# A change to a kernel

A Trainium2 kernel in Tile. Each change is traced through the code before it is run; then its result is given, and at the end why.

## The inputs

From the reference program:

~~~python
D_MODEL = 1024
BATCH = 1
SEQ = 512
DEPTH = 2
CHUNK = 64
N_A_LAYERS = DEPTH // 2
N_B_LAYERS = DEPTH - N_A_LAYERS
MLA_HEADS = 8
Q_LORA = 384
KV_LORA = 256
NOPE_DIM = 128
ROPE_DIM = 64
V_DIM = 128
ROPE_THETA = 10000.0
Q_BLOCK = 128
B_HEADS = 16
B_HEAD_DIM = 64
LEFT_CHUNKS = 8
BAND = (LEFT_CHUNKS + 1) * CHUNK
MAX_REL = 256
REL_TABLE = MAX_REL + CHUNK
D_FF = -(-8 * D_MODEL // (3 * 256)) * 256
EPS = 1e-6
DEPTH_2 = 1
N_HEADS = 8
HEAD_DIM = 64
N_KV_GROUPS = 2
HEADS_PER_GROUP = N_HEADS // N_KV_GROUPS
ATTN_WIDTH = N_HEADS * HEAD_DIM
KV_WIDTH = N_KV_GROUPS * HEAD_DIM
CMP_BLOCK = 32
CMP_STRIDE = 16
CMP_HIDDEN = 128
SEL_BLOCK = 64
SEL_TOP = 16
WINDOW = 512
Q_CHUNK = 64
FORCE_BONUS = 1.0e4
NEG_INF = -1.0e30
CONV_CH = 512
CONV_WIDTH = 31
FFN_DIM = 2816
FFN_CONV_WIDTH = 3
NORM_EPS = 1e-6
IN_SIZES = (ATTN_WIDTH, KV_WIDTH, KV_WIDTH, KV_WIDTH, KV_WIDTH, KV_WIDTH, KV_WIDTH,
            3 * N_HEADS, 2 * CONV_CH, 2 * D_MODEL)
N_IN = sum(IN_SIZES)
def setup_inputs(seed=0):
    out = dict(first_inputs(seed))
    for name, value in second_inputs(seed + 1).items():
        if name != "x":
            out[name + "_2"] = value
    return out
def setup_inputs(seed=0):
    import zlib
    import numpy as np
    out = dict(_drawn_inputs(seed))
    spreads = {}
    factors = {'norm1_g_2': 4.783,
     'cmp_pe_k_2': 8.0,
     'cmp_pe_v_2': 7.585,
     'cmp_k_w1_2': 5.377,
     'cmp_k_w2_2': 5.47,
     'conv_dw_b_2': 8.0,
     'conv_ln_g_2': 5.845,
     'conv_ln_b_2': 22.098,
     'norm2_g_2': 2.827,
     'ffn_dw_b_2': 7.447}
    for name, (base, spread) in spreads.items():
        noise = np.random.default_rng([zlib.crc32(name.encode()), seed]).standard_normal(out[name].shape)
        drawn = base * np.exp(spread * noise) if base else spread * noise
        out[name] = __import__('jax').numpy.asarray(drawn.astype(out[name].dtype))
    for name, factor in factors.items():
        out[name] = (out[name] * factor).astype(out[name].dtype)
    return out
~~~

## The kernel

This version passes the check below.

~~~python
import math
from contextlib import ExitStack
import concourse.bass as bass
import concourse.tile as tile
from concourse import mybir
from concourse.masks import make_identity
F32 = mybir.dt.float32
F32R = mybir.dt.float32r
I32 = mybir.dt.int32
AF = mybir.ActivationFunctionType
ALU = mybir.AluOpType
AX = mybir.AxisListType
PSUM = bass.MemoryType.PSUM
P = 128
S = 512
D = 1024
NT = S // P
NK = D // P
FF = 2816
NF = FF // P
EPS = 1e-6
NEG = -1.0e30
MLA_H, Q_LORA, KV_LORA, NOPE, ROPE, VD = 8, 384, 256, 128, 64, 128
B_H, HD = 16, 64
N_H, G, J = 8, 2, 4
NCMP = 32
CONV_CH, CONV_W = 512, 31
PAD = CONV_W - 1
class Net:
    def __init__(self, ctx, tc, A, out):
        self.tc, self.nc, self.A, self.out = tc, tc.nc, A, out
        pool = lambda name, **k: ctx.enter_context(tc.tile_pool(name=name, **k))
        self.const = pool("const", bufs=1)
        self.wp = pool("wp", bufs=1)
        self.xp = pool("xp", bufs=1)
        self.scrp = pool("scrp", bufs=1)
        self.smallp = pool("smallp", bufs=8)
        self.psp = pool("psp", bufs=1, space=PSUM)
        self.n = 0
        nc = self.nc
        self.ident = self.const.tile([P, P], F32, name="ident")
        make_identity(nc, self.ident)
        self.nhalf = self.const.tile([P, 1], F32, name="nhalf")
        nc.gpsimd.memset(self.nhalf, -0.5)
        self.X = [self.xp.tile([P, D], F32, name=f"X{t}") for t in range(NT)]
        self.xH = self.xL = None
    def nm(self, s):
        self.n += 1
        return f"{s}_{self.n}"
    def ps(self, tag):
        bufs = {"a": 3, "s": 2, "t": 2, "o": 1}[tag]
        return self.psp.tile([P, 512], F32, tag=tag, bufs=bufs, name=self.nm("ps" + tag))
    def scr(self, cols=512, dtype=F32):
        return self.scrp.tile([P, 512], dtype, tag="scr", bufs=6, name=self.nm("scr"))[:, :cols]
    def small(self, cols=1):
        return self.smallp.tile([P, 4], F32, tag="sm", bufs=24, name=self.nm("sm"))[:, :cols]
    def gain(self, src, cols=D):
        t = self.scrp.tile([P, D], F32, tag="gain", bufs=2, name=self.nm("gain"))
        self.nc.sync.dma_start(t[:, :cols], src.to_broadcast([P, cols]))
        return t
    def split(self, H, L, src, scale=None):
        if scale is not None:
            self.nc.scalar.activation(H, src, AF.Copy, scale=scale)
            self.nc.vector.scalar_tensor_tensor(L, src, scale, H.bitcast(F32), op0=ALU.mult, op1=ALU.subtract)
            return
        self.nc.scalar.copy(H, src)
        self.nc.vector.tensor_sub(L, src, H.bitcast(F32))
    def wload(self, src, shape, gains=None):
        nc = self.nc
        a, b = shape
        n = a * b
        raw = self.wp.tile([P, 1024], F32, tag="raw", bufs=2, name=self.nm("raw"))
        H = self.wp.tile([P, 1024], F32R, tag="wH", bufs=5, name=self.nm("wH"))
        L = self.wp.tile([P, 1024], F32R, tag="wL", bufs=5, name=self.nm("wL"))
        view = lambda t: t[:, :n].rearrange("p (a b) -> p a b", a=a)
        raw3, H3, L3 = view(raw), view(H), view(L)
        nc.sync.dma_start(raw3, src)
        if gains is None:
            self.split(H[:, :n], L[:, :n], raw[:, :n])
        else:
            for i in range(a):
                g = gains[:, i:i + 1]
                nc.scalar.activation(H3[:, i], raw3[:, i], AF.Copy, scale=g)
                nc.vector.scalar_tensor_tensor(
                    L3[:, i], raw3[:, i], g, H3[:, i].bitcast(F32), op0=ALU.mult, op1=ALU.subtract)
        return H3, L3
    def mm3(self, ps, sH, sL, mH, mL, first, last):
        nc = self.nc
        nc.tensor.matmul(ps, sH, mH, start=first, stop=False)
        nc.tensor.matmul(ps, sH, mL, start=False, stop=False)
        nc.tensor.matmul(ps, sL, mH, start=False, stop=last)
    def projT(self, items, nk, xH, xL, segs=((0, S),)):
        for lo, hi in segs:
            for ps, wH, wL in items:
                for k in range(nk):
                    self.mm3(ps[:, lo:hi], wH(k), wL(k), xH(k)[:, lo:hi], xL(k)[:, lo:hi], k == 0, k == nk - 1)
    def rstd(self, ms, more=0.0):
        r = self.small()
        self.nc.gpsimd.tensor_scalar(r, ms, more, EPS, op0=ALU.add, op1=ALU.add)
        self.nc.gpsimd.tensor_tensor(r, r, self.nhalf, op=ALU.pow)
        return r
    def new_xT(self):
        self.xH = self.xp.tile([P, NK, S], F32R, tag="xH", name=self.nm("xH"))
        self.xL = self.xp.tile([P, NK, S], F32R, tag="xL", name=self.nm("xL"))
    def xh(self, k):
        return self.xH[:, k]
    def xl(self, k):
        return self.xL[:, k]
    def prenorm(self, t, g):
        nc = self.nc
        tok = slice(t * P, (t + 1) * P)
        ms = self.small(2)
        for h in range(2):
            nc.scalar.activation(self.scr(), self.X[t][:, h * 512:(h + 1) * 512], AF.Square,
                                 scale=1.0 / 32, accum_out=ms[:, h:h + 1])
        r = self.rstd(ms[:, 0:1], ms[:, 1:2])
        for h in range(2):
            xn = self.scr()
            xs = self.X[t][:, h * 512:(h + 1) * 512]
            if g is None:
                nc.vector.tensor_scalar(xn, xs, r, None, op0=ALU.mult)
            else:
                nc.vector.scalar_tensor_tensor(xn, xs, r, g[:, h * 512:(h + 1) * 512], op0=ALU.mult, op1=ALU.mult)
            ps = self.ps("s")
            for k in range(4):
                nc.tensor.transpose(ps[:, k * P:(k + 1) * P], xn[:, k * P:(k + 1) * P], self.ident)
            ps4 = ps.rearrange("p (k c) -> p k c", k=4)
            self.split(self.xH[:, 4 * h:4 * h + 4, tok], self.xL[:, 4 * h:4 * h + 4, tok], ps4)
    def down(self, nk, sH, sL, src, on_half, on_done):
        nch = nk // 2
        tail = 3
        acc = [[self.ps(x) for x in ("s", "s", "t", "o")], None]
        def block(h, c, H, L, t):
            tok = slice(t * P, (t + 1) * P)
            for i in range(2):
                k = 2 * c + i
                ps = acc[h][t]
                self.nc.tensor.matmul(ps, sH(k)[:, tok], H[:, i], start=k == 0, stop=False)
                self.nc.tensor.matmul(ps, sH(k)[:, tok], L[:, i], start=False, stop=False)
                self.nc.tensor.matmul(ps, sL(k)[:, tok], H[:, i], start=False, stop=k == nk - 1)
        for c in range(nch):
            w = self.wload(src(0, c), (2, 512))
            for t in range(NT):
                block(0, c, *w, t)
        for t in range(NT):
            on_half(t, acc[0][t])
        acc[1] = [self.ps(x) for x in ("a", "a", "a", "t")]
        for c in range(nch - tail):
            w = self.wload(src(1, c), (2, 512))
            for t in range(NT):
                block(1, c, *w, t)
        ws = [self.wload(src(1, c), (2, 512)) for c in range(nch - tail, nch)]
        for t in range(NT):
            for i, w in enumerate(ws):
                block(1, nch - tail + i, *w, t)
            on_done(t, acc[0][t], acc[1][t])
    def down_norm(self, nk, sH, sL, src, post_g, then):
        nc = self.nc
        ms = [self.small(2) for t in range(NT)]
        post_g = self.gain(post_g)
        then = then()
        def sq(t, ps, i):
            nc.scalar.activation(self.scr(), ps, AF.Square, scale=1.0 / 32, accum_out=ms[t][:, i:i + 1])
        def done(t, p0, p1):
            sq(t, p1, 1)
            r = self.rstd(ms[t][:, 0:1], ms[t][:, 1:2])
            for h, ps in enumerate((p0, p1)):
                c = slice(h * 512, (h + 1) * 512)
                y = self.scr()
                nc.vector.scalar_tensor_tensor(y, ps, r, post_g[:, c], op0=ALU.mult, op1=ALU.mult)
                nc.gpsimd.tensor_tensor(self.X[t][:, c], self.X[t][:, c], y, op=ALU.add)
            then(t)
        self.down(nk, sH, sL, src, lambda t, ps: sq(t, ps, 0), done)
    def down_add(self, nk, sH, sL, src, then):
        nc = self.nc
        then = then()
        def half(t, ps, h=0):
            c = slice(h * 512, (h + 1) * 512)
            nc.vector.tensor_add(self.X[t][:, c], self.X[t][:, c], ps)
        def done(t, p0, p1):
            half(t, p1, 1)
            then(t)
        self.down(nk, sH, sL, src, half, done)
    def ffn(self, wa, wb, wd, fin, conv=None):
        nc = self.nc
        with self.tc.tile_pool(name=self.nm("ffn"), bufs=1) as fp:
            fH = fp.tile([P, NF, S], F32R, name=self.nm("fH"))
            fL = fp.tile([P, NF, S], F32R, name=self.nm("fL"))
            def finish(f, pa, pb):
                if conv is None:
                    s = self.scr()
                    nc.scalar.activation(s, pa, AF.Silu)
                    o = self.scr()
                    nc.vector.tensor_mul(o, s, pb)
                else:
                    us = []
                    for ps, c in ((pa, f), (pb, NF + f)):
                        u = self.scr()
                        nc.scalar.activation(u, ps, AF.Identity, scale=conv[:, c, 2:3], bias=conv[:, c, 3:4])
                        for d in (1, 2):
                            nc.vector.scalar_tensor_tensor(
                                u[:, d:], ps[:, :S - d], conv[:, c, 2 - d:3 - d], u[:, d:], op0=ALU.mult, op1=ALU.add)
                        us.append(u)
                    nc.scalar.activation(us[0], us[0], AF.Silu)
                    o = us[0]
                    nc.vector.tensor_mul(o, us[0], us[1])
                self.split(fH[:, f], fL[:, f], o)
            f = 0
            while f < NF:
                n = 2 if f == 0 else 1
                items, segs = [], ((0, 256), (256, 512)) if f == 0 else ((0, S),)
                for g in range(f, f + n):
                    for w in (wa, wb):
                        H, L = self.wload(w(g), (NK, P))
                        items.append((self.ps("t" if len(items) == 3 else "a"),
                                      lambda k, H=H: H[:, k], lambda k, L=L: L[:, k]))
                self.projT(items, NK, self.xh, self.xl, segs)
                for g in range(n):
                    finish(f + g, items[2 * g][0], items[2 * g + 1][0])
                f += n
            fin(NF, lambda k: fH[:, k], lambda k: fL[:, k], wd)
    def softmax_pv(self, ap, scores, bias, gate, pv, first, last):
        nc = self.nc
        mn, sm, rc = self.small(NT), self.small(NT), self.small(NT)
        s = []
        for i in range(NT):
            n = (i + 1) * P
            c = slice(i, i + 1)
            ps = self.ps("s")[:, :n]
            scores(i, ps)
            si = ap.tile([P, n], F32, tag=f"s{i}", bufs=2, name=self.nm("s"))
            nc.vector.tensor_tensor_reduce(si, ps, bias[:, S - n:], op0=ALU.add, op1=ALU.min, scale=1.0,
                                           scalar=-NEG, accum_out=mn[:, c])
            nc.scalar.activation(si, si, AF.Exp, scale=-1.0, bias=mn[:, c], accum_out=sm[:, c])
            nc.vector.reciprocal(rc[:, c], sm[:, c])
            if gate is None:
                nc.vector.tensor_scalar(si, si, rc[:, c], None, op0=ALU.mult)
            elif i == NT - 1:
                nc.vector.tensor_mul(rc[:, c], rc[:, c], gate(i))
                nc.scalar.activation(si, si, AF.Copy, scale=rc[:, c])
            else:
                nc.vector.tensor_scalar(si, si, rc[:, c], gate(i), op0=ALU.mult, op1=ALU.mult)
            s.append(si)
        for j in range(NT):
            n = S - j * P
            pt = self.ps("t")[:, :n]
            for i in range(j, NT):
                nc.tensor.transpose(pt[:, (i - j) * P:(i - j + 1) * P], s[i][:, j * P:(j + 1) * P], self.ident)
            pH = ap.tile([P, n], F32R, tag=f"pH{j}", name=self.nm("pH"))
            pL = ap.tile([P, n], F32R, tag=f"pL{j}", name=self.nm("pL"))
            self.split(pH, pL, pt)
            pv(j, pH, pL, j * P, first and j == 0, last and j == NT - 1)
    def stack_q(self, ap, ps, half, scale=1.0, bufs=4):
        nc = self.nc
        q = ap.tile([P, S], F32R, tag="qs", bufs=bufs, name=self.nm("qs"))
        r = slice(64 * half, 64 * half + 64)
        o = slice(64 - 64 * half, 128 - 64 * half)
        nc.scalar.activation(q[r], ps[r], AF.Copy, scale=scale)
        nc.vector.scalar_tensor_tensor(q[o], ps[r], scale, q[r].bitcast(F32), op0=ALU.mult, op1=ALU.subtract)
        return q
    def stack_k(self, ap, ps, half, bufs, dma=True):
        nc = self.nc
        kA = ap.tile([P, S], F32R, tag="kA", bufs=bufs, name=self.nm("kA"))
        kB = ap.tile([P, S], F32R, tag="kB", bufs=bufs, name=self.nm("kB"))
        r = slice(64 * half, 64 * half + 64)
        o = slice(64 - 64 * half, 128 - 64 * half)
        nc.scalar.copy(kA[r], ps[r])
        nc.vector.tensor_sub(kB[r], ps[r], kA[r].bitcast(F32))
        if dma:
            nc.gpsimd.dma_start(kA[o], kA[r])
            nc.gpsimd.dma_start(kB[o], kB[r])
        else:
            nc.scalar.copy(kA[o], ps[r])
            nc.vector.tensor_sub(kB[o], ps[r], kA[r].bitcast(F32))
        return kA, kB
    def scores64(self, q, kA, kB):
        nc = self.nc
        def f(i, ps):
            n = (i + 1) * P
            qi = q[:, i * P:(i + 1) * P]
            nc.tensor.matmul(ps, qi, kA[:, :n], start=True, stop=False)
            nc.tensor.matmul(ps, qi, kB[:, :n], start=False, stop=True)
        return f
    def pv64(self, po, v):
        nc = self.nc
        def f(j, pH, pL, lo, first, last):
            nc.tensor.matmul(po[:, lo:], v(j), pH, start=first, stop=False)
            nc.tensor.matmul(po[:, lo:], v(j), pL, start=False, stop=last)
        return f
    def merge64(self, po, o, half):
        nc = self.nc
        r = slice(64 * half, 64 * half + 64)
        x = slice(64 - 64 * half, 128 - 64 * half)
        nc.scalar.copy(o[r], po[x])
        return nc.vector.tensor_add(o[r], o[r], po[r])
    def rope_tables(self, ap):
        nc, A = self.nc, self.A
        n = NT * 32
        pos_i = ap.tile([P, NT], I32, name="pos_i")
        nc.sync.dma_start(pos_i, A["positions"])
        pos = ap.tile([P, NT], F32, name="pos")
        nc.vector.tensor_copy(pos, pos_i)
        inv = ap.tile([P, 32], F32, name="inv")
        nc.sync.dma_start(inv, A["inv_freq"].to_broadcast([P, 32]))
        ang = self.scr(n)
        for t in range(NT):
            nc.vector.tensor_scalar(ang[:, t * 32:(t + 1) * 32], inv, pos[:, t:t + 1], None, op0=ALU.mult)
        MAGIC = 12582912.0
        INV2PI = 1.0 / (2.0 * math.pi)
        C = (6.28125, 0.0019340515136718750, 2.0 * math.pi - 6.28125 - 0.0019340515136718750)
        res = []
        for name, quarter in (("cos", 0.25), ("sin", 0.0)):
            k = self.scr(n)
            r = ap.tile([P, n], F32, name="r" + name)
            nc.vector.tensor_scalar(k, ang, INV2PI, quarter, op0=ALU.mult, op1=ALU.add)
            nc.vector.tensor_scalar(k, k, MAGIC, None, op0=ALU.add)
            nc.vector.tensor_scalar(k, k, MAGIC, None, op0=ALU.subtract)
            nc.vector.scalar_tensor_tensor(r, k, -C[0], ang, op0=ALU.mult, op1=ALU.add)
            for c in C[1:]:
                nc.vector.scalar_tensor_tensor(r, k, -c, r, op0=ALU.mult, op1=ALU.add)
            if quarter:
                nc.vector.tensor_scalar(r, r, math.pi / 2, None, op0=ALU.add)
            nc.vector.tensor_scalar(r, r, -3.1415925, 3.1415925, op0=ALU.max, op1=ALU.min)
            nc.scalar.activation(r, r, AF.Sin)
            res.append(r.rearrange("p (t f) -> p t f", t=NT))
        return res
    def rope(self, dst, src, cos, sin, h):
        nc = self.nc
        bc = lambda a: a.unsqueeze(1).to_broadcast([P, h, 32])
        t1, t2 = src[:, :, 0:32], src[:, :, 32:64]
        m = self.scr(2 * h * 32).rearrange("p (s h f) -> p s h f", s=2, h=h)
        nc.vector.tensor_mul(dst[:, :, 0:32], t1, bc(cos))
        nc.vector.tensor_mul(dst[:, :, 32:64], t2, bc(cos))
        nc.vector.tensor_mul(m[:, 0], t2, bc(sin))
        nc.vector.tensor_mul(m[:, 1], t1, bc(sin))
        nc.vector.tensor_sub(dst[:, :, 0:32], dst[:, :, 0:32], m[:, 0])
        nc.vector.tensor_add(dst[:, :, 32:64], dst[:, :, 32:64], m[:, 1])
    def mla(self, post_g, then):
        nc, A = self.nc, self.A
        scale = -(NOPE + ROPE) ** -0.5
        with self.tc.tile_pool(name="mla", bufs=1) as ap:
            cos, sin = self.rope_tables(ap)
            gqkv = self.gain(A["mla_g"], Q_LORA + KV_LORA)
            mask = self.scrp.tile([P, D], F32, tag="gain", bufs=2, name="cmask")[:, :S]
            nc.gpsimd.memset(mask, 0.0)
            nc.gpsimd.memset(mask[0:64, S - 64:], -NEG)
            NC = 6
            cH = ap.tile([P, NC, S], F32R, name="cH")
            cL = ap.tile([P, NC, S], F32R, name="cL")
            w1 = [self.wload(A["mla_wa1"][c], (2, 512)) for c in range(4)]
            pa = []
            for t in range(NT):
                tok = slice(t * P, (t + 1) * P)
                p = self.ps("aaao"[t])
                for k in range(NK):
                    H, L = w1[k // 2]
                    self.mm3(p, self.xh(k)[:, tok], self.xl(k)[:, tok], H[:, k % 2], L[:, k % 2], k == 0, k == NK - 1)
                pa.append(p)
            w2 = [self.wload(A["mla_wa2"][c], (4, 192)) for c in range(2)]
            for t in range(NT):
                tok = slice(t * P, (t + 1) * P)
                p1, p2 = pa[t], self.ps("s")
                for k in range(NK):
                    H, L = w2[k // 4]
                    self.mm3(p2[:, :192], self.xh(k)[:, tok], self.xl(k)[:, tok], H[:, k % 4], L[:, k % 4],
                             k == 0, k == NK - 1)
                ms = self.small(4)
                j = self.scr()
                nc.scalar.activation(j[:, :384], p1[:, :384], AF.Square, scale=Q_LORA ** -0.5, accum_out=ms[:, 0:1])
                nc.scalar.activation(j[:, 384:512], p1[:, 384:], AF.Square, scale=1 / 16, accum_out=ms[:, 1:2])
                nc.scalar.activation(j[:, 0:128], p2[:, :128], AF.Square, scale=1 / 16, accum_out=ms[:, 2:3])
                rq, rk = self.rstd(ms[:, 0:1]), self.rstd(ms[:, 1:2], ms[:, 2:3])
                n1, n2 = self.scr(), self.scr(256)
                nc.vector.scalar_tensor_tensor(n1[:, :384], p1[:, :384], rq, gqkv[:, :384], op0=ALU.mult, op1=ALU.mult)
                nc.vector.scalar_tensor_tensor(n1[:, 384:], p1[:, 384:], rk, gqkv[:, 384:512], op0=ALU.mult, op1=ALU.mult)
                nc.vector.scalar_tensor_tensor(n2[:, :128], p2[:, :128], rk, gqkv[:, 512:640], op0=ALU.mult, op1=ALU.mult)
                kr = n2[:, 128:].rearrange("p (h f) -> p h f", h=2)
                self.rope(kr[:, 0:1], p2[:, 128:192].unsqueeze(1), cos[:, t], sin[:, t], 1)
                nc.vector.tensor_copy(kr[:, 1:2], kr[:, 0:1])
                for n, src, lo in ((4, n1, 0), (2, n2, 4)):
                    ps = self.ps("t")
                    for b in range(n):
                        nc.tensor.transpose(ps[:, b * P:(b + 1) * P], src[:, b * P:(b + 1) * P], self.ident)
                    self.split(cH[:, lo:lo + n, tok], cL[:, lo:lo + n, tok],
                               ps[:, :n * P].rearrange("p (b c) -> p b c", b=n))
            kA, kB = cH[:, 5], cL[:, 5]
            qr = ap.tile([P, MLA_H, S], F32R, name="qr")
            wr = [self.wload(A["mla_wqr"][:, 0:2], (2, 512)), self.wload(A["mla_wqr"][:, 2:3], (1, 512))]
            for t in range(NT):
                tok = slice(t * P, (t + 1) * P)
                p = self.ps("a")
                for k in range(3):
                    H, L = wr[k // 2]
                    self.mm3(p, cH[:, k, tok], cL[:, k, tok], H[:, k % 2], L[:, k % 2], k == 0, k == 2)
                rot = self.scr()
                self.rope(rot.rearrange("p (h f) -> p h f", h=8), p.rearrange("p (h f) -> p h f", h=8),
                          cos[:, t], sin[:, t], 8)
                ps = self.ps("t")
                for b in range(4):
                    nc.tensor.transpose(ps[:, b * P:(b + 1) * P], rot[:, b * P:(b + 1) * P], self.ident)
                ps4 = ps.rearrange("p (b c) -> p b c", b=4)
                for half in range(2):
                    r = slice(64 * half, 64 * half + 64)
                    o = slice(64 - 64 * half, 128 - 64 * half)
                    nc.scalar.activation(qr[r, half::2, tok], ps4[r], AF.Copy, scale=scale)
                    nc.vector.scalar_tensor_tensor(qr[o, half::2, tok], ps4[r], scale,
                                                   qr[r, half::2, tok].bitcast(F32), op0=ALU.mult, op1=ALU.subtract)
            self.new_xT()
            oH, oL = self.xH, self.xL
            for hp in range(MLA_H // 2):
                wq = self.wload(A["mla_wqn"][hp], (3, 256))
                wkv = self.wload(A["mla_wkv"][hp], (2, 512))
                qn, kn = [], []
                for e in range(2):
                    for w, nk, base, off, lst, tag in ((wq, 3, 0, e * 128, qn, "qn"), (wkv, 2, 3, e * 256, kn, "kn")):
                        p = self.ps("a")
                        self.projT([(p, lambda k: w[0][:, k, off:off + P], lambda k: w[1][:, k, off:off + P])], nk,
                                   lambda k: cH[:, base + k], lambda k: cL[:, base + k])
                        H = ap.tile([P, S], F32R, tag=tag + "H", bufs=2, name=self.nm(tag))
                        L = ap.tile([P, S], F32R, tag=tag + "L", bufs=2, name=self.nm(tag))
                        self.split(H, L, p, scale if lst is qn else None)
                        lst.append((H, L))
                v = [[ap.tile([P, NT, P], F32R, tag=tag, bufs=3, name=self.nm(tag)) for tag in ("vH", "vL")]
                     for e in range(2)]
                wv = [x.rearrange("p k (h c) -> p k h c", h=2)[:, :, :, 128:] for x in wkv]
                for t2 in range(2):
                    p = self.ps("a")
                    for t in (2 * t2, 2 * t2 + 1):
                        tok = slice(t * P, (t + 1) * P)
                        pp = p[:, (t % 2) * 256:(t % 2) * 256 + 256].rearrange("p (h c) -> p h c", h=2)
                        for k in range(2):
                            self.mm3(pp, cH[:, 3 + k, tok], cL[:, 3 + k, tok], wv[0][:, k], wv[1][:, k], k == 0, k == 1)
                    for e in range(2):
                        self.split(v[e][0][:, 2 * t2:2 * t2 + 2], v[e][1][:, 2 * t2:2 * t2 + 2],
                                   p.rearrange("p (t c) -> p t c", t=2)[:, :, e * 128:(e + 1) * 128])
                for e in range(2):
                    h = 2 * hp + e
                    vH, vL = v[e]
                    (qH, qL), (kH, kL) = qn[e], kn[e]
                    def scores(i, ps):
                        n, q = (i + 1) * P, slice(i * P, (i + 1) * P)
                        nc.tensor.matmul(ps, qr[:, h, q], kA[:, :n], start=True, stop=False)
                        nc.tensor.matmul(ps, qr[:, h, q], kB[:, :n], start=False, stop=False)
                        self.mm3(ps, qH[:, q], qL[:, q], kH[:, :n], kL[:, :n], False, True)
                    po = self.ps("o")
                    def pv(j, pH, pL, lo, first, last):
                        self.mm3(po[:, lo:], vH[:, j], vL[:, j], pH, pL, first, last)
                    self.softmax_pv(ap, scores, mask, None, pv, True, True)
                    self.split(oH[:, h], oL[:, h], po)
            self.new_xT()
            self.down_norm(MLA_H, lambda k: oH[:, k], lambda k: oL[:, k], lambda h, c: A["mla_wo"][h, c], post_g, then)
    def chunked(self, post_g, then):
        nc, A = self.nc, self.A
        with self.tc.tile_pool(name="chk", bufs=1) as ap:
            gk = ap.tile([P, NK], F32, name="gk")
            gq = ap.tile([P, NK], F32, name="gq")
            nc.sync.dma_start(gk, A["kv_src_g"])
            nc.sync.dma_start(gq, A["pre1_g"])
            oH = ap.tile([P, NK, S], F32R, name="o1H")
            oL = ap.tile([P, NK, S], F32R, name="o1L")
            for hq in range(B_H // 4):
                def load2(src, g):
                    w = [self.wload(src[hq, c], (4, 256), g[:, 4 * c:4 * c + 4]) for c in range(2)]
                    return (lambda k: w[k // 4][0][:, k % 4]), (lambda k: w[k // 4][1][:, k % 4])
                segs = ((0, 256), (256, 512)) if hq == 0 else ((0, S),)
                qk = []
                for src, g in ((A["wq1"], gq), (A["wk1"], gk)):
                    H, L = load2(src, g)
                    items = [(self.ps("a"), lambda k, e=e: H(k)[:, e * P:(e + 1) * P],
                              lambda k, e=e: L(k)[:, e * P:(e + 1) * P]) for e in range(2)]
                    self.projT(items, NK, self.xh, self.xl, segs)
                    if g is gq:
                        qk.append([self.stack_q(ap, items[e // 2][0], e % 2, -0.125) for e in range(4)])
                    else:
                        qk.append([self.stack_k(ap, items[e // 2][0], e % 2, 4) for e in range(4)])
                H, L = load2(A["wv1"], gk)
                v = ap.tile([P, NT, 4, P], F32R, tag="v", bufs=1, name=self.nm("v"))
                for t in range(NT):
                    tok = slice(t * P, (t + 1) * P)
                    p = self.ps("a")[:, :256]
                    for k in range(NK):
                        self.mm3(p, self.xh(k)[:, tok], self.xl(k)[:, tok], H(k), L(k), k == 0, k == NK - 1)
                    self.split(v[:, t, :, 0:64], v[:, t, :, 64:128], p.rearrange("p (h c) -> p h c", h=4))
                for e in range(4):
                    h = 4 * hq + e
                    bias = ap.tile([P, S], F32, tag="bias", bufs=2, name=self.nm("bias"))
                    nc.sync.dma_start(bias, A["rel"][h])
                    nc.scalar.activation(bias, bias, AF.Copy, scale=-1.0)
                    nc.gpsimd.memset(bias[0:64, S - 64:], -NEG)
                    po = self.ps("o")
                    self.softmax_pv(ap, self.scores64(qk[0][e], *qk[1][e]), bias, None,
                                    self.pv64(po, lambda j, e=e: v[:, j, e]), True, True)
                    if e % 2 == 0:
                        o = self.scr()
                    self.merge64(po, o, e % 2)
                    if e % 2:
                        self.split(oH[:, h // 2], oL[:, h // 2], o)
            self.new_xT()
            self.down_norm(NK, lambda k: oH[:, k], lambda k: oL[:, k], lambda h, c: A["wo1"][h, c], post_g, then)
    def compress(self, cp, st, w1s):
        nc = self.nc
        w1 = cp.tile([P, 16, P], F32, tag="w1", bufs=1, name=self.nm("w1"))
        nc.sync.dma_start(w1, w1s)
        ph = self.ps("s")
        for l in range(16):
            nc.tensor.matmul(ph[:, :96].rearrange("p (g n) -> p g n", g=G + 1), w1[:, l],
                             st[:, :, 2 * l:2 * l + 16 * 31 + 1:16], start=l == 0, stop=l == 15)
        b = self.small()
        nc.vector.tensor_copy(b, ph[:, 64:65])
        hid = cp.tile([P, 64], F32, tag="hid", bufs=2, name=self.nm("hid"))
        nc.scalar.activation(hid, ph[:, :64], AF.Gelu_apprx_tanh, bias=b)
        return hid
    def nsa_block(self, then):
        nc, A = self.nc, self.A
        with ExitStack() as es:
            op = es.enter_context(self.tc.tile_pool(name="nsa_o", bufs=1))
            o2 = [op.tile([P, S], F32, name=f"o2_{c}") for c in range(4)]
            cw = op.tile([P, 4, CONV_W + 3], F32, name="cw")
            z2 = op.tile([P, 4, S], F32, name="z2")
            zs = [op.tile([P, PAD + S], F32, tag="z", bufs=4, name=f"z{c}") for c in range(4)]
            att = ExitStack()
            ap = att.enter_context(self.tc.tile_pool(name="nsa", bufs=1))
            def tproj(c, segs=((0, S),)):
                w = self.wload(A["win_t"][c], (NK, P))
                p = self.ps("a")
                self.projT([(p, lambda k: w[0][:, k], lambda k: w[1][:, k])], NK, self.xh, self.xl, segs)
                return p
            TQ, TKC, TVC, TKS, TU, TGM = 0, 4, 5, 6, 7, 15
            dist = ap.tile([P, S], F32, name="dist")
            nc.gpsimd.iota(dist, pattern=[[1, S]], base=-384, channel_multiplier=-1,
                           allow_small_or_imprecise_dtypes=True)
            nc.gpsimd.affine_select(dist, dist, pattern=[[-1, S]], compare_op=ALU.is_ge, fill=NEG,
                                    base=384, channel_multiplier=1)
            distc = ap.tile([P, NT, NCMP], F32, name="distc")
            nc.gpsimd.iota(distc, pattern=[[-P, NT], [16, NCMP]], base=31, channel_multiplier=-1,
                           allow_small_or_imprecise_dtypes=True)
            nc.gpsimd.affine_select(distc, distc, pattern=[[P, NT], [-16, NCMP]], compare_op=ALU.is_ge, fill=NEG,
                                    base=-31, channel_multiplier=1)
            valid = ap.tile([P, NT], F32, name="valid")
            nc.gpsimd.memset(valid, 1.0)
            nc.gpsimd.affine_select(valid, valid, pattern=[[P, NT]], compare_op=ALU.is_ge, fill=0.0,
                                    base=-31, channel_multiplier=1)
            quad = ap.tile([P, J], F32, name="quad")
            nc.gpsimd.memset(quad, 0.0)
            for j in range(J):
                nc.gpsimd.memset(quad[32 * j:32 * j + 32, j:j + 1], 1.0)
            def glu(c):
                pa, pg = tproj(TU + c), tproj(TU + 4 + c)
                sg = self.scr()
                nc.scalar.activation(sg, pg, AF.Sigmoid)
                nc.gpsimd.memset(zs[c][:, :PAD], 0.0)
                nc.vector.tensor_mul(zs[c][:, PAD:], sg, pa)
            def conv(c):
                nc.vector.tensor_scalar(z2[:, c], zs[c][:, 0:S], cw[:, c, 0:1], cw[:, c, CONV_W:CONV_W + 1],
                                        op0=ALU.mult, op1=ALU.add)
                for w in range(1, CONV_W):
                    nc.vector.scalar_tensor_tensor(z2[:, c], zs[c][:, w:w + S], cw[:, c, w:w + 1], z2[:, c],
                                                   op0=ALU.mult, op1=ALU.add)
            kcd = ap.tile([P, G * NCMP], F32, name="kcd")
            vcp = ap.tile([P, G, J, P], F32R, name="vcp")
            nc.sync.dma_start(cw, A["conv_w"])
            with self.tc.tile_pool(name="cmp", bufs=1) as cp:
                sts = []
                first = ((0, 256), (256, 512))
                ws = [self.wload(A["win_t"][c], (NK, P)) for c in (TKC, TVC)]
                ps2 = [self.ps("a"), self.ps("a")]
                self.projT([(ps2[i], lambda k, w=w: w[0][:, k], lambda k, w=w: w[1][:, k]) for i, w in enumerate(ws)],
                           NK, self.xh, self.xl, first)
                for i in range(2):
                    st = cp.tile([P, G + 1, 528], F32, name=self.nm("st"))
                    nc.gpsimd.memset(st[:, :G, 511:], 0.0)
                    nc.gpsimd.memset(st[:, G], 0.0)
                    nc.sync.dma_start(st[:, G, 0:32:2], A[("cmp_pe_k", "cmp_pe_v")[i]])
                    for g in range(G):
                        src = ps2[i][64 * g:64 * g + 64]
                        nc.vector.tensor_copy(st[0:64, g, 0:512], src)
                        nc.scalar.copy(st[64:128, g, 0:511], src[:, 1:])
                    sts.append(st)
                glu(0)
                w2k = cp.tile([P, P], F32, name="w2k")
                for e in range(2):
                    nc.sync.dma_start(w2k[:, 64 * e:64 * e + 64], A["cmp_k_w2"])
                w2v = cp.tile([P, 64], F32, name="w2v")
                nc.sync.dma_start(w2v, A["cmp_v_w2"])
                hk = self.compress(cp, sts[0], A["cmp_k_w1"])
                hv = self.compress(cp, sts[1], A["cmp_v_w1"])
                p = self.ps("s")
                nc.tensor.matmul(p[:, :64], w2k, hk, start=True, stop=True)
                nc.vector.tensor_copy(kcd, p[:, :64])
                for g in range(G):
                    h4 = self.scr(P)
                    nc.vector.tensor_copy(h4.rearrange("p (j n) -> p j n", j=J),
                                          hv[:, g * 32:(g + 1) * 32].unsqueeze(1).to_broadcast([P, J, NCMP]))
                    p = self.ps("s")
                    nc.tensor.matmul(p[:, :64], h4, w2v, start=True, stop=True)
                    vq = self.scr(J * 64).rearrange("p (j c) -> p j c", j=J)
                    nc.vector.tensor_tensor(vq, p[:, :64].unsqueeze(1).to_broadcast([P, J, 64]),
                                            quad.unsqueeze(2).to_broadcast([P, J, 64]), op=ALU.mult)
                    self.split(vcp[:, g, :, 0:64], vcp[:, g, :, 64:128], vq)
            gates = ap.tile([P, NT, 24], F32, name="gates")
            vS = ap.tile([P, NT, G, P], F32R, name="vS")
            vW = ap.tile([P, NT, G, P], F32R, name="vW")
            wn = [self.wload(A["win_n"][c], (2, 408)) for c in range(4)]
            pkw = self.ps("s")
            for t in range(NT):
                tok = slice(t * P, (t + 1) * P)
                p = self.ps("a")
                for k in range(NK):
                    H, L = wn[k // 2]
                    self.mm3(p[:, :408], self.xh(k)[:, tok], self.xl(k)[:, tok], H[:, k % 2], L[:, k % 2],
                             k == 0, k == NK - 1)
                kw = self.scr(P)
                nc.vector.tensor_copy(kw, p[:, 128:256])
                nc.tensor.transpose(pkw[:, tok], kw, self.ident)
                for dst, lo in ((vS, 0), (vW, 256)):
                    self.split(dst[:, t, :, 0:64], dst[:, t, :, 64:128],
                               p[:, lo:lo + 128].rearrange("p (g c) -> p g c", g=G))
                nc.scalar.activation(gates[:, t], p[:, 384:408], AF.Sigmoid)
            kw_t = ap.tile([P, S], F32, name="kw_t")
            nc.vector.tensor_copy(kw_t, pkw)
            ks_t = ap.tile([P, S], F32, name="ks_t")
            nc.scalar.copy(ks_t, tproj(TKS))
            conv(0)
            with self.tc.tile_pool(name="att2", bufs=1) as tp:
                for g in range(G):
                    kS, kW = self.stack_k(tp, ks_t, g, 2, False), self.stack_k(tp, kw_t, g, 2, False)
                    q = []
                    pc = self.ps("s")
                    for pr in range(2):
                        p = tproj(TQ + 2 * g + pr)
                        for e in range(2):
                            q.append(self.stack_q(tp, p, e, -0.125))
                    for j in range(J):
                        for i in range(NT):
                            c = (i * J + j) * NCMP
                            nc.tensor.matmul(pc[:, c:c + NCMP], q[j][:, i * P:(i + 1) * P].bitcast(F32),
                                             kcd[:, g * NCMP:(g + 1) * NCMP], start=True, stop=True)
                    sc = self.scr()
                    sc4 = sc.rearrange("p (i j n) -> p i j n", i=NT, j=J)
                    pc4 = pc.rearrange("p (i j n) -> p i j n", i=NT, j=J)
                    for j in range(J):
                        nc.vector.scalar_tensor_tensor(sc4[:, :, j], distc, 2.0 ** -(4 * g + j + 1), pc4[:, :, j],
                                                       op0=ALU.mult, op1=ALU.subtract)
                    s16 = sc.rearrange("p (r n) -> p r n", n=NCMP)
                    mx = tp.tile([P, 16], F32, tag="mxc", bufs=2, name=self.nm("mxc"))
                    sm = tp.tile([P, 16], F32, tag="smc", bufs=2, name=self.nm("smc"))
                    bc = lambda a: a.unsqueeze(2).to_broadcast([P, 16, NCMP])
                    nc.vector.tensor_reduce(mx, s16, axis=AX.X, op=ALU.max)
                    nc.vector.tensor_sub(s16, s16, bc(mx))
                    nc.scalar.activation(sc, sc, AF.Exp)
                    nc.vector.tensor_reduce(sm, s16, axis=AX.X, op=ALU.add)
                    nc.vector.reciprocal(sm, sm)
                    sm4 = sm.rearrange("p (i j) -> p i j", i=NT)
                    nc.vector.tensor_mul(sm4, sm4, gates[:, :, 12 * g:12 * g + 12:3])
                    nc.vector.tensor_mul(sm4, sm4, valid.unsqueeze(2).to_broadcast([P, NT, J]))
                    nc.vector.tensor_mul(s16, s16, bc(sm))
                    pt = self.ps("t")
                    for i in range(NT):
                        nc.tensor.transpose(pt[:, i * P:(i + 1) * P], sc[:, i * P:(i + 1) * P], self.ident)
                    pcH, pcL = self.scr(dtype=F32R), self.scr(dtype=F32R)
                    self.split(pcH, pcL, pt)
                    for j in range(J):
                        h = 4 * g + j
                        alibi = tp.tile([P, S], F32, tag="alibi", bufs=2, name=self.nm("alibi"))
                        nc.scalar.activation(alibi, dist, AF.Copy, scale=-2.0 ** -(h + 1))
                        po = self.ps("o")
                        for n in range(2):
                            nc.tensor.matmul(po, vcp[:, g, j], (pcH, pcL)[n], start=n == 0, stop=False)
                        for br, kk, v in ((1, kS, vS), (2, kW, vW)):
                            self.softmax_pv(tp, self.scores64(q[j], *kk), alibi,
                                            lambda i: gates[:, i, 3 * h + br:3 * h + br + 1],
                                            self.pv64(po, lambda jj: v[:, jj, g]), False, br == 2)
                        last = self.merge64(po, o2[h // 2], j % 2)
                        if (g, j) in ((0, 0), (0, 2), (1, 0)):
                            c = 1 + g * 2 + j // 2
                            glu(c)
            att.close()
            yp = es.enter_context(self.tc.tile_pool(name="yp", bufs=1))
            half = lambda n: yp.tile([P, 4, S], F32R, tag="half", bufs=2, name=self.nm(n))
            oH, oL = half("oH"), half("oL")
            for c in range(4):
                self.split(oH[:, c], oL[:, c], o2[c])
            t2 = lambda n, dtype=F32: yp.tile([P, S], dtype, tag="t2", bufs=20, name=self.nm(n))
            def gate(c, n):
                gt = t2(n)
                nc.scalar.activation(gt, tproj(TGM + c), AF.Sigmoid)
                return gt
            def branch(gt, f, b, sH, sL):
                w = self.wload(A["wbr"][b, f], (4, P))
                p = self.ps("a")
                self.projT([(p, lambda k: w[0][:, k], lambda k: w[1][:, k])], 4,
                           lambda k: sH[:, k], lambda k: sL[:, k])
                nc.vector.tensor_mul(gt, gt, p)
            ma, gb = [], []
            for f in range(NK):
                ma.append(gate(f, "ga"))
                branch(ma[f], f, 0, oH, oL)
            for f in range(NK):
                gb.append(gate(NK + f, "gb"))
            with self.tc.issue_after(last.ins):
                for c in (1, 2, 3):
                    conv(c)
            zn = [op.tile([P, PAD + S], F32, tag="z", bufs=4, name=f"zn{t}")[:, :S] for t in range(NT)]
            yH, yL = half("yH"), half("yL")
            for t in range(NT):
                ps = self.ps("s")
                for c in range(4):
                    nc.tensor.transpose(ps[:, c * P:(c + 1) * P], z2[:, c, t * P:(t + 1) * P], self.ident)
                st = self.smallp.tile([P, 8], F32, tag="bn", bufs=4, name=self.nm("bn"))
                nc.vector.bn_stats(st[:, 0:6], ps)
                nc.vector.bn_aggr(st[:, 6:8], st[:, 0:6])
                r = self.rstd(st[:, 7:8])
                nc.vector.tensor_scalar(zn[t], ps, st[:, 6:7], r, op0=ALU.subtract, op1=ALU.mult)
            for c in range(4):
                ps = self.ps("t")
                for t in range(NT):
                    nc.tensor.transpose(ps[:, t * P:(t + 1) * P], zn[t][:, c * P:(c + 1) * P], self.ident)
                y = self.scr()
                nc.scalar.activation(y, ps, AF.Silu, scale=cw[:, c, CONV_W + 1:CONV_W + 2],
                                     bias=cw[:, c, CONV_W + 2:CONV_W + 3])
                self.split(yH[:, c], yL[:, c], y)
            m = []
            for f in range(NK):
                branch(gb[f], f, 1, yH, yL)
                nc.vector.tensor_add(gb[f], gb[f], ma[f])
                m.append((t2("mH", F32R), t2("mL", F32R)))
                self.split(*m[f], gb[f])
            self.new_xT()
            self.down_add(NK, lambda k: m[k][0], lambda k: m[k][1], lambda h, c: A["wout"][h, c], then)
    def run(self, stop=99):
        nc, A = self.nc, self.A
        stages = []
        for t in range(NT):
            for h in range(2):
                nc.sync.dma_start(self.X[t][:, h * 512:(h + 1) * 512], A["x"][t * P:(t + 1) * P, h * 512:(h + 1) * 512])
        self.new_xT()
        g = self.gain(A["attn_pre_g"][0:1])
        for t in range(NT):
            self.prenorm(t, g)
        def done():
            for t in range(NT):
                nc.sync.dma_start(self.out[t * P:(t + 1) * P], self.X[t])
        def norm_with(src):
            def start():
                g = None if src is None else self.gain(src)
                return lambda t: self.prenorm(t, g)
            return start
        nothing = lambda: lambda t: None
        row = lambda k, l: A[k][l:l + 1]
        self.mla(row("attn_post_g", 0), norm_with(row("ffn_pre_g", 0)) if stop > 0 else nothing)
        if stop <= 0:
            return done()
        ff = lambda l: (lambda f: A["w_gate"][l, f], lambda f: A["w_up"][l, f], lambda h, c: A["w_down"][l, h, c])
        def back(post_g, then):
            def fin(*a):
                self.new_xT()
                self.down_norm(*a, post_g, then)
            return fin
        self.ffn(*ff(0), back(row("ffn_post_g", 0), norm_with(None)))
        if stop <= 1:
            return done()
        self.chunked(row("attn_post_g", 1), norm_with(row("ffn_pre_g", 1)))
        if stop <= 2:
            return done()
        self.ffn(*ff(1), back(row("ffn_post_g", 1), norm_with(A["norm1_g"])))
        if stop <= 3:
            return done()
        self.nsa_block(norm_with(A["norm2_g"]))
        if stop <= 4:
            return done()
        cw = self.smallp.tile([P, 2 * NF, 4], F32, tag="fcw", bufs=1, name="ffn_cw")
        nc.sync.dma_start(cw, A["ffn_conv"])
        def final():
            fg = self.gain(A["final_g"])
            return lambda t: last(t, fg)
        def last(t, fg):
            ms = self.small(2)
            for h in range(2):
                nc.scalar.activation(self.scr(), self.X[t][:, h * 512:(h + 1) * 512], AF.Square,
                                     scale=1.0 / 32, accum_out=ms[:, h:h + 1])
            r = self.rstd(ms[:, 0:1], ms[:, 1:2])
            for h in range(2):
                c = slice(h * 512, (h + 1) * 512)
                y = self.scr()
                nc.vector.scalar_tensor_tensor(y, self.X[t][:, c], r, fg[:, c], op0=ALU.mult, op1=ALU.mult)
                nc.sync.dma_start(self.out[t * P:(t + 1) * P, c], y)
        self.ffn(lambda f: A["w_up2"][f], lambda f: A["w_up2"][NF + f], lambda h, c: A["w_down2"][h, c],
                 lambda *a: self.down_add(*a, final), conv=cw)
def layout(i):
    import numpy as np
    c = lambda a: np.ascontiguousarray(np.asarray(a))
    i = {k: np.asarray(v) for k, v in i.items()}
    def cols(w, n):
        K, M = w.shape
        return c(w.reshape(K // P, P, M // n, n).transpose(2, 1, 0, 3))
    def rows(w, k, n):
        K, M = w.shape
        return c(w.reshape(K // (k * P), k, P, M // n, n).transpose(3, 0, 2, 1, 4))
    o = {"x": c(i["x"][0])}
    o["positions"] = c(i["positions"].reshape(NT, P).T)
    o["inv_freq"] = (np.float32(1.0) / (10000.0 ** (np.arange(0, 64, 2) / 64)).astype(np.float32)).reshape(1, 32)
    for k in ("attn_pre_g", "attn_post_g", "ffn_pre_g", "ffn_post_g"):
        o[k] = c(i[k])
    o["pre1_g"] = c(i["attn_pre_g"][1].reshape(NK, P).T)
    o["kv_src_g"] = c(i["kv_src_g"].reshape(NK, P).T)
    o["mla_g"] = c(np.concatenate([i["mla_g_q"], i["mla_g_kv"]], axis=1))
    wa = i["mla_w_a"][0]
    o["mla_wa1"] = rows(wa[:, :512], 2, 512)[0]
    o["mla_wa2"] = rows(wa[:, 512:], 4, 192)[0]
    uq = i["mla_w_uq"][0].reshape(Q_LORA, MLA_H, NOPE + ROPE)
    o["mla_wqn"] = cols(uq[:, :, :NOPE].reshape(Q_LORA, -1), 256)
    o["mla_wqr"] = cols(uq[:, :, NOPE:].reshape(Q_LORA, -1), 512)[0]
    o["mla_wkv"] = cols(i["mla_w_ukv"][0], 512)
    o["mla_wo"] = rows(i["mla_w_o"][0], 2, 512)
    o["w_gate"] = np.stack([cols(w, P) for w in i["ffn_w_gate"]])
    o["w_up"] = np.stack([cols(w, P) for w in i["ffn_w_up"]])
    o["w_down"] = np.stack([rows(w, 2, 512) for w in i["ffn_w_down"]])
    o["wq1"] = c(rows(i["b_w_q"][0], 4, 256))
    o["wk1"] = c(rows(i["w_kv_shared"][:, :D], 4, 256))
    o["wv1"] = c(rows(i["w_kv_shared"][:, D:], 4, 256))
    o["wo1"] = rows(i["b_w_o"][0], 2, 512)
    rel = np.arange(P)[:, None] - np.arange(S)[None, :] + 384
    o["rel"] = c(i["b_rel_table"][0][:, np.clip(rel, -63, 256) + 63])
    o["norm1_g"] = c(i["norm1_g_2"])
    o["norm2_g"] = c(i["norm2_g_2"])
    o["final_g"] = c(i["final_g_2"].reshape(1, D))
    w = i["w_in_2"][0]
    o["win_t"] = cols(np.concatenate([w[:, 0:512], w[:, 512:768], w[:, 768:896], w[:, 1304:]], axis=1), P)
    o["win_n"] = rows(w[:, 896:1304], 2, 408)[0]
    for k in ("k", "v"):
        o[f"cmp_pe_{k}"] = c(i[f"cmp_pe_{k}_2"][0].reshape(16, P).T)
        o[f"cmp_{k}_w1"] = cols(i[f"cmp_{k}_w1_2"][0], P)[0]
        o[f"cmp_{k}_w2"] = c(i[f"cmp_{k}_w2_2"][0])
    o["conv_w"] = c(np.concatenate([i["conv_dw_w_2"][0], i["conv_dw_b_2"], i["conv_ln_g_2"], i["conv_ln_b_2"]])
                    .T.reshape(4, P, CONV_W + 3).transpose(1, 0, 2))
    o["wbr"] = np.stack([cols(i["w_attn_br_2"][0], P), cols(i["w_conv_br_2"][0], P)])
    o["wout"] = rows(i["w_out_2"][0], 2, 512)
    o["w_up2"] = cols(i["ffn_w_up_2"][0], P)
    o["ffn_conv"] = c(np.concatenate([i["ffn_dw_w_2"][0], i["ffn_dw_b_2"]]).T.reshape(2 * NF, P, 4).transpose(1, 0, 2))
    o["w_down2"] = rows(i["ffn_w_down_2"][0], 2, 512)
    return o
def kernel(**inputs):
    import numpy as np
    import concourse.bacc as bacc
    from concourse.bass_utils import run_bass_kernel_spmd
    arrays = {f"in_{k}_dram": v for k, v in layout(inputs).items()}
    nc = bacc.Bacc("TRN2", target_bir_lowering=False, num_devices=1)
    A = {k[3:-5]: nc.dram_tensor(k, v.shape, mybir.dt.from_np(v.dtype), kind="ExternalInput").ap()
         for k, v in arrays.items()}
    out = nc.dram_tensor("out_0_dram", (S, D), F32, kind="ExternalOutput").ap()
    with tile.TileContext(nc) as tc, ExitStack() as ctx:
        Net(ctx, tc, A, out).run()
    r = run_bass_kernel_spmd(nc, [arrays], core_ids=[0])
    return np.asarray(r.results[0]["out_0_dram"]).reshape(1, S, D)
~~~

## The check

Each version is built for the chip and then run in the instruction-level simulator with its race detector on. The run must end, and the outputs must be finite and agree with the reference within bounds. A version can fail by a data race, a semaphore race, a deadlock, NaN or inf, wrong values, a read of memory that it has not written, or a refusal by the build. The simulator fills memory that was never written with NaN and refuses most reads of bytes that still belong to an earlier tile. Tile gives a tile its slot at its first write; tiles of one tag take their slots in the order in which the code first writes them, while other ready work may be reordered; a deadlock over slots is found when the kernel is built. The race detector takes semaphore waits and drains, with what follows from them, as order. Queue order serves between TensorE's matmuls and transposes, except in the row-tile case below; on another engine it does not order a compute instruction's write after an earlier compute instruction's read, whatever the distance. It also counts as data races, when nothing orders them, two engines on one PSUM bank and 32-partition quadrant, reads included; two matmuls from different row tiles of one tiling mode into one bank and quadrant; and two Pool instructions in which different Q7 cores both read or both write the same 16 partitions, the cores being counted from each operand's start partition. A wait on an engine's compute instruction covers its earlier compute instructions. Most reads of SBUF or PSUM bytes last written under another tensor's name are refused, padding included.

## Change 1, to the kernel above

~~~diff
--- before.py
+++ after.py
@@ -129,7 +129,7 @@
     def down(self, nk, sH, sL, src, on_half, on_done):
         nch = nk // 2
         tail = 3
-        acc = [[self.ps(x) for x in ("s", "s", "t", "o")], None]
+        acc = [[self.ps(x) for x in "ssto"], None]
         def block(h, c, H, L, t):
             tok = slice(t * P, (t + 1) * P)
             for i in range(2):
@@ -144,7 +144,7 @@
                 block(0, c, *w, t)
         for t in range(NT):
             on_half(t, acc[0][t])
-        acc[1] = [self.ps(x) for x in ("a", "a", "a", "t")]
+        acc[1] = [self.ps(x) for x in "aaao"]
         for c in range(nch - tail):
             w = self.wload(src(1, c), (2, 512))
             for t in range(NT):
@@ -442,12 +442,11 @@
                         nc.tensor.matmul(ps, qr[:, h, q], kA[:, :n], start=True, stop=False)
                         nc.tensor.matmul(ps, qr[:, h, q], kB[:, :n], start=False, stop=False)
                         self.mm3(ps, qH[:, q], qL[:, q], kH[:, :n], kL[:, :n], False, True)
-                    po = self.ps("o")
+                    po = self.ps("oa"[h % 2])
                     def pv(j, pH, pL, lo, first, last):
                         self.mm3(po[:, lo:], vH[:, j], vL[:, j], pH, pL, first, last)
                     self.softmax_pv(ap, scores, mask, None, pv, True, True)
                     self.split(oH[:, h], oL[:, h], po)
-            self.new_xT()
             self.down_norm(MLA_H, lambda k: oH[:, k], lambda k: oL[:, k], lambda h, c: A["mla_wo"][h, c], post_g, then)
     def chunked(self, post_g, then):
         nc, A = self.nc, self.A
@@ -487,7 +486,7 @@
                     nc.sync.dma_start(bias, A["rel"][h])
                     nc.scalar.activation(bias, bias, AF.Copy, scale=-1.0)
                     nc.gpsimd.memset(bias[0:64, S - 64:], -NEG)
-                    po = self.ps("o")
+                    po = self.ps("oa"[h % 2])
                     self.softmax_pv(ap, self.scores64(qk[0][e], *qk[1][e]), bias, None,
                                     self.pv64(po, lambda j, e=e: v[:, j, e]), True, True)
                     if e % 2 == 0:
@@ -663,7 +662,7 @@
                         h = 4 * g + j
                         alibi = tp.tile([P, S], F32, tag="alibi", bufs=2, name=self.nm("alibi"))
                         nc.scalar.activation(alibi, dist, AF.Copy, scale=-2.0 ** -(h + 1))
-                        po = self.ps("o")
+                        po = self.ps("oa"[h % 2])
                         for n in range(2):
                             nc.tensor.matmul(po, vcp[:, g, j], (pcH, pcL)[n], start=n == 0, stop=False)
                         for br, kk, v in ((1, kS, vS), (2, kW, vW)):
@@ -695,7 +694,7 @@
             for f in range(NK):
                 ma.append(gate(f, "ga"))
                 branch(ma[f], f, 0, oH, oL)
-            for f in range(NK):
+            for f in range(NK - 2):
                 gb.append(gate(NK + f, "gb"))
             with self.tc.issue_after(last.ins):
                 for c in (1, 2, 3):
@@ -719,6 +718,8 @@
                 nc.scalar.activation(y, ps, AF.Silu, scale=cw[:, c, CONV_W + 1:CONV_W + 2],
                                      bias=cw[:, c, CONV_W + 2:CONV_W + 3])
                 self.split(yH[:, c], yL[:, c], y)
+            for f in range(NK - 2, NK):
+                gb.append(gate(NK + f, "gb"))
             m = []
             for f in range(NK):
                 branch(gb[f], f, 1, yH, yL)
~~~

### Trace

1. The hunks in order.
 - `down`, first half: `acc[0]` tags become the string `"ssto"`. Tags s, s, t, o.
 - `down`, second half: `acc[1]` goes from a, a, a, t to `"aaao"`, so its fourth tile moves from tag t to tag o.
 - `mla`: `po` takes tag `"oa"[h % 2]`, o for even h and a for odd h. The `self.new_xT()` before `down_norm` is removed.
 - `chunked` and `nsa_block`: `po` alternates the same way.
 - `nsa_block`: the gb gate loop covers f = 0..5 first, and f = 6, 7 move after the convolution's transposes. Tag t2 in `yp`, tag a in PSUM, and the weight tags are touched.

2. Hunk 1. Iterating `"ssto"` gives 's', 's', 't', 'o', exactly the old tuple. Nothing alters here.

3. Hunk 2, slots. `ps` has `bufs = {"a": 3, "s": 2, "t": 2, "o": 1}[tag]`, eight one-bank tiles in all. In `down`, `acc[0]` takes both s slots, one t and the sole o. Before the change, `acc[1]` took three a slots and the other t, so all eight tiles were live together. Now `acc[1]` takes three a slots and asks for an o, while one t slot is left idle. Question: is `acc[0][3]` dead by the time `acc[1][3]` is first written?

4. The first write of `acc[1][3]` is in `block(1, 0, *w, 3)`: `self.nc.tensor.matmul(ps, sH(k)[:, tok], H[:, i], start=k == 0, stop=False)` with h = 1, c = 0, t = 3. With nk = 8 (mla), nch = 4 and `nch - tail` = 1, so this is the single trip c = 0 of the second-half loop. It needs the only o slot, which `acc[0][3]` holds since `block(0, 0, ..., 3)`.

5. The accessors of `acc[0][3]` under `down_norm`. The first-half matmuls write it. `on_half(3, acc[0][3])` is `sq(t, ps, 0)`, an ACT Square that reads it. It is then passed again: `on_done(t, acc[0][t], acc[1][t])`, and `done` runs `for h, ps in enumerate((p0, p1))` with `nc.vector.scalar_tensor_tensor(y, ps, r, post_g[:, c], ...)`. At h = 0, `ps` is `acc[0][3]`. The tile's release depends on all its accessors, so it waits on that VectorE read.

6. What that read needs: `r = self.rstd(ms[t][:, 0:1], ms[t][:, 1:2])`, and `ms[3][:, 1:2]` comes from `sq(t, p1, 1)` with p1 = `acc[1][3]`. The square over the second half needs the finished accumulation in `acc[1][3]`. The chain is therefore:
 - first matmul into `acc[1][3]` waits for the o slot;
 - the o slot waits for the `scalar_tensor_tensor` on `acc[0][3]`;
 - that op waits for r;
 - r waits for `sq` of `acc[1][3]`;
 - that `sq` waits for the matmuls into `acc[1][3]`.
 The cycle closes. Reordering other ready work cannot break it, because every link is a data or slot dependency. Could the second o tile get another slot? Both have tag o in the same pool with bufs = 1, so no.

7. Who meets it. `mla` calls `self.down_norm(MLA_H, ...)` on the default `stop=99` path, so it occurs in the first stage. `back` (both first FFNs) and `chunked` call `down_norm` as well. `down_add` would be free: `half` reads `acc[0][t]` in `on_half`, and its `done` ignores p0, so `acc[0][3]` is released before the second half needs it.

8. Hunk 3, the removed `new_xT`. `oH, oL = self.xH, self.xL` after the earlier `new_xT`, so now `prenorm(t)` writes into the tile that `down` reads as `sH`. Question: does prenorm of token block t overwrite attention output still to be read? Block t is read as `sH(k)[:, tok]`, and the loop `for i, w in enumerate(ws): block(1, nch - tail + i, *w, t)` issues every remaining read of block t before `on_done(t, ...)`. Prenorm writes `self.xH[:, 4 * h:4 * h + 4, tok]`, the same token columns only. Blocks t+1..3 read other columns. The write after read crosses engines (TensorE reads, ACT and VectorE write), and Tile derives that wait from tracked accesses. Shapes agree: MLA_H = NK = 8. The following `ffn` reads `self.xh`, the same tile holding normalised data. No fault in values.

9. `po` alternation in `mla`. Even h uses o, odd h uses a. While an odd `po` is live, its loop takes only s and t tiles. The next pair's projections can use two other a slots, and `po` is released after `self.split(oH[:, h], oL[:, h], po)`, which depends on no later a tile. All pv matmuls in `softmax_pv` go to the `po` of the same iteration, because `pv` is called inside that iteration. This closes.

10. `chunked`: h = 4*hq + e, so parity is that of e. `merge64(po, o, e % 2)` reads `po` at once, and the next group's a tiles can wait on it without any loop back. `nsa_block`: h = 4*g + j. For odd j `po` is an a tile, and `glu(c)`, which needs two a tiles, is emitted only for j = 0 or 2, when `po` is an o tile. `tproj` for the next g comes after the merge. No cycle.

11. The gate split. `gb[6]` and `gb[7]` are first written after the `yH` splits and before `branch(gb[f], f, 1, ...)`. Tag t2 still sees ma 0..7 and gb 0..7 in that order before the first `mH`: 16 of 20 slots, as before. `gate` reads `self.xh` through `tproj`, and `self.new_xT()` comes only after the m loop, so xH still holds the input. `branch` at f = 6 finds `gb[6]` filled. Each gate's a tile is released by its Sigmoid. No fault.

12. Weighing. The in-place xH write, the alternating `po` and the moved gates all close. The o tag in `acc[1]` does not: under `down_norm` two tiles of a one-slot tag must be live together, and the second must be finished before the first can be read for the last time. This is certain on every schedule, and the Tile build, which allocates slots, would meet it in the MLA output projection before anything runs. The forecast is a slot deadlock found at the build.

Verdict before the run: it deadlocks (chance of passing: 2 in 100).

### Result

The version deadlocked.

~~~text
DeadlockException: Deadlock detected!
Tile gain_733_3897 (needed by I-3898, InstDMACopy from kernel.py::59) is waiting for a slot of tag 'gain' of pool 'scrp' (bufs=2); all of that tag's slots are held by gain_418_1885, gain_419_1887.
Tile wH_512_2307 (needed by I-2310, InstTensorCopy from kernel.py::66) is waiting for a slot of tag 'wH' of pool 'wp' (bufs=5); all of that tag's slots are held by wH_445_2026, wH_448_2056, wH_451_2062, wH_454_2068, wH_508_2300.
Tile pso_443_2024 (needed by I-2049, InstMatmult from kernel.py::138) is waiting for a slot of tag 'o' of pool 'psp' (bufs=1); all of that tag's slots are held by pso_423_1892.
Tile raw_519_2320 (needed by I-2323, InstDMACopy from kernel.py::77) is waiting for a slot of tag 'raw' of pool 'wp' (bufs=2); all of that tag's slots are held by raw_511_2306, raw_515_2313.
If the tiles on a line above must be live at the same time, raise bufs= for their tag or give some of them another tag.
  line 852, in kernel: with tile.TileContext(nc) as tc, ExitStack() as ctx:
~~~

## Trying a fix

Steps 3 to 6 found this fault. `pso_423_1892` is `acc[0][3]`, and `pso_443_2024`, needed by matmul I-2049, is `acc[1][3]`. The gain, wH and raw lines are waits behind that cycle. The fourth second-half tile needs the idle t slot.

~~~diff
--- before.py
+++ after.py
@@ -145,5 +145,5 @@
         for t in range(NT):
             on_half(t, acc[0][t])
-        acc[1] = [self.ps(x) for x in "aaao"]
+        acc[1] = [self.ps(x) for x in "aaat"]
         for c in range(nch - tail):
             w = self.wload(src(1, c), (2, 512))
~~~

With `"aaat"`, both halves together hold three a, two s, two t and one o tile, exactly the eight available, so `acc[1][3]` no longer waits for `acc[0][3]`. The in-place `xH`, alternating `po` and split gates stay and now face the check for the first time. Odd `po` tiles have no a tile first written during their life, and t2 reaches 16 of 20 before `mH`. A hidden slot wait or race is the remaining, small risk. Chance of passing: 91 in 100.

The patched version passed the check.

The pass confirms that giving `acc[1][3]` the second t slot removes the wait; the patched version was not run on a chip. It cures the fault without added order. It takes hunk 2 back to the tags that it replaced, so under `down_norm` no t slot stays free through the second half. That no a tile is first written during the life of an odd `po` holds only in code order: ready projections of the next pair may be started earlier, in the other a slots, as step 9 allows. `"sstt"` for `acc[0]` would be another place to mend, with `"aaao"` kept, but was not tried. The other hunks passed only together, so none is proven alone.

## Why change 1 failed

Two tiles of one tag that must be live together need two slots of that tag, even where a slot of another tag is idle. The rule comes from the message: a tile waits until a slot of its own tag is free. Before the change the tags a, a, a, t in `acc[1]` asked for no second o tile while `acc[0][3]` held the sole o slot.

On a chip. The build stops while the instructions are being ordered, so no program exists and nothing reaches a chip.

The trace in hindsight. The forecast was right: the version deadlocked at the build. Steps 3 to 6 decided it and hold, and step 7 placed it first in the MLA output projection. The failing version stopped at the build, so it tested no values and no races in steps 8 to 11. The patched version keeps the in-place `xH` write, the alternating `po` and the moved gates, and passes with all three together. No second fault showed.

To carry over. When a change moves accumulators between PSUM tags, count for each tag the tiles that must be live together, and ask whether the last use of the earlier one depends on anything written to the later one.
